# A change to a kernel

A Trainium2 kernel in raw Bass. Each change is traced through the code before it is run; then its result is given, and at the end why.

## The inputs

From the reference program:

~~~python
D_MODEL = 1024
BATCH = 1
SEQ = 2048
DEPTH = 1
DEC_BATCH = 8
DEC_SEQ = 4
PAST_LEN = 2048
PAGE_SIZE = 128
W_GROUP = D_MODEL // 4
D_MIX = 4 * W_GROUP
N_HEADS = 4
HEAD_DIM = W_GROUP // N_HEADS
N_IN_COLS = 9 * W_GROUP
CONV_A = 4
CONV_B = 3
RGLRU_C = 8.0
POOL_WINDOWS = (2, 4, 8, 16)
POOL_BUF = max(POOL_WINDOWS) - 1
POOL_GROUP = W_GROUP // len(POOL_WINDOWS)
D_FF = 4 * D_MODEL
Q_BLOCK = 128
SB_BIAS_INIT = -7.0
ALPHA = (2.0 * DEPTH) ** 0.25
BETA = (8.0 * DEPTH) ** -0.25
LN_EPS = 1e-5
kernel_name = "hybrid_parallel_heads_decode_step"
~~~

The reference program's inputs, by name, type and shape:

~~~text
x_prompt: float32 [1, 2048, 1024]
x_sample: float32 [8, 4, 1024]
cache_k: float32 [1, 160, 128, 4, 64]
cache_v: float32 [1, 160, 128, 4, 64]
state_rglru_h: float32 [1, 8, 256]
state_conv_a: float32 [1, 8, 3, 256]
state_conv_b: float32 [1, 8, 2, 256]
state_pool: float32 [1, 8, 15, 256]
page_table: int32 [8, 16]
ln_in_g: float32 [1024]
ln_in_b: float32 [1024]
w_in: float32 [1, 1024, 2304]
conv_a_w: float32 [1, 4, 256]
conv_a_b: float32 [1, 256]
lru_wa: float32 [1, 4, 64, 64]
lru_ba: float32 [1, 256]
lru_wx: float32 [1, 4, 64, 64]
lru_bx: float32 [1, 256]
lru_lambda: float32 [1, 256]
conv_b_w: float32 [1, 3, 256]
sb_bias: float32 [1, 4]
pool_w: float32 [1, 4, 64, 64]
pool_scale: float32 [1, 256]
w_out: float32 [1, 1024, 1024]
ln1_g: float32 [1, 1024]
ln1_b: float32 [1, 1024]
w_ff1: float32 [1, 1024, 4096]
w_ff2: float32 [1, 4096, 1024]
ln2_g: float32 [1, 1024]
ln2_b: float32 [1, 1024]
~~~

## The kernel

This version passes the check below. Parts that the changes do not touch are left out, as marked.

~~~python
from contextlib import ExitStack, contextmanager
import numpy as np
import concourse.bass as bass
from concourse import mybir
F32 = mybir.dt.float32
F32R = mybir.dt.float32r
I32 = mybir.dt.int32
ACT = mybir.ActivationFunctionType
ALU = mybir.AluOpType
P = 128
D = 1024
KT = D // P
SEQ = 2048
DECB, DECT = 8, 4
SMP = DECB * DECT
TOK = SEQ + SMP
BLK = 416
NB = TOK // BLK
ROW = 104
NR = BLK // ROW
NC_IN = 18
FT = 32
HF = FT // 2
# ... lines 24 to 39 left out
PAST = NPG * PAGE
RING = 4
# ... lines 42 to 44 left out
CHW = 512
ALPHA = 2.0 ** 0.25
EPS = 1e-5
# ... lines 48 to 57 left out
NATB = NR * NB
# ... lines 59 to 74 left out
def step_at(n):
    if n < KT:
        return "out", 0, 0, n
    if n < PRE:
        return "late", 0, 0, n - KT
    b, r = divmod(n - PRE, STEPS_B)
    if r < 48:
        q, i = divmod(r, 16)
        return ("up", b, q, i) if i < KT else ("down", b, q, i - KT)
    if r < 56:
        return "up", b, 3, r - 48
    if b < NB - 1 and r < 64:
        return "out", b + 1, 0, r - 56
    return "down", b, 3, r % 8
def tile_at(n):
    kind, b, q, i = step_at(n)
    if kind == "out":
        return NC_IN + i
# ... lines 93 to 101 left out
STEPS_B = FT + FT + KT
PRE = KT + 2
N_STEPS = PRE + NB * STEPS_B - KT
# ... lines 105 to 120 left out
FIN = NC_IN - GRP
P_STEPS = [(p, b) for b in range(NB) for p in range(GRP)]
P_STEPS += [(p, b) for p in range(GRP, FIN) for b in range(NB)]
P_STEPS += [(p, b) for b in range(NB) for p in range(FIN, NC_IN) if b < NB - 1 or p < NC_IN - 2]
N_P = len(P_STEPS)
# ... lines 126 to 128 left out
STORES = [16 * len(range(u, N_P, STG)) for u in range(STG)]
# ... lines 130 to 152 left out
    return [tau] if 0 <= tau < ALONE else []
V_AT_STEP = {78: 0, 81: 1, 83: 2}
V_AT_SLOT = {24: 3, 40: 4, 60: 5, 80: 6, 110: 7}
def v_made(h, a):
    return 2 * a + h // 2
# ... lines 158 to 163 stand in the diff
    return v, i, CHW if a < c else (i + 1) * P, a == c
def build(nc, x_all, w_all, pvec, lnp, rows2, gates_a, gates_x, poolw, sbh, sbr, masks, ident_d, ck, cv, ptab,
          st_h, st_a, st_b, st_p, y_out, kv_out, so_out):
    ctx = ExitStack()
    with ctx:
        def sb(name, shape, dt=F32, stack=ctx):
            return stack.enter_context(nc.sbuf_tensor(name, shape, dt))
        def sem(name):
            return ctx.enter_context(nc.semaphore(name))
        proj_d = nc.dram_tensor("proj_scratch", (NC_IN, P, TOK), F32, kind="Internal").ap()
# ... lines 174 to 176 left out
        PS = ctx.enter_context(nc.psum_tensor("PS", [P, 8, 512], F32))
        ident = sb("ident", [P, P])
        raw = sb("w_raw", [P, 2, KT * P])
        wh = sb("w_hi", [P, 2, KT * P], F32R)
        wl = sb("w_lo", [P, 2, KT * P], F32R)
# ... lines 182 to 187 left out
        bn = sb("bn", [P, 4, 2, 6])
        mv = sb("mv", [P, 4, 2])
        var = sb("var", [P, 4])
        std = sb("std", [P, 4])
        rstd = sb("rstd", [P, 4])
# ... lines 193 to 197 left out
        with ExitStack() as e1:
# ... lines 199 to 201 left out
            with ExitStack() as f:
# ... lines 203 to 206 left out
                rows_a = sb("rows_a", [P, NR, D], F32, f)
# ... lines 208 to 227 left out
        with ExitStack() as e1:
            sb("x2_and_x3", [P, 2, 2, KT, BLK], F32, e1)
            rows_b = sb("rows_b", [P, NR, D], F32, e1)
# ... lines 231 to 241 left out
        def wp_hi(p):
            if p >= NC_IN:
                return w_hi(p - NC_IN)
            return wh[:, p_slot(p), :] if p_slot(p) < 2 else whp[p_slot(p) - 2][:, :]
        def wp_lo(p):
            if p >= NC_IN:
                return w_lo(p - NC_IN)
            return wl[:, p_slot(p), :] if p_slot(p) < 2 else wlp[p_slot(p) - 2][:, :]
        with ExitStack() as e:
# ... lines 251 to 253 left out
            acc = sb("mlp_sum", [P, KT, BLK], F32, e)
            hh = sb("h_hi", [P, KT, BLK], F32R, e)
            hl = sb("h_lo", [P, KT, BLK], F32R, e)
# ... lines 257 to 288 left out
            gb2 = sb("gb2", [P, 2, D], F32, e)
# ... lines 290 to 293 left out
            with ExitStack() as e3:
                nat3 = sb("nat3", [P, NR, D], F32, e3)
# ... lines 296 to 299 left out
        def w_hi(n):
            return wh[:, n % 3 - 1, :] if n % 3 else whc[:, :]
        def w_lo(n):
            return wl[:, n % 3 - 1, :] if n % 3 else wlc[:, :]
        s_const = sem("const_in")
        s_raw = [sem("raw_in0"), sem("raw_in1")]
        s_wh, s_wl = sem("w_hi_made"), sem("w_lo_made")
        s_xin, s_t1st = [sem("xin_in_a"), sem("xin_in_b")], [sem(f"x1_stored{n}") for n in range(4)]
        s_ve, s_std, s_nmr = sem("var_made"), sem("std_made"), sem("nmr_made")
        s_nat, s_natv = sem("tile_normalised"), sem("tile_normalised_by_vector")
# ... lines 310 to 348 left out
        s_afree = sem("a_pair_used")
        s_yh, s_yl = sem("y_hi_made"), sem("y_lo_made")
        s_step, s_oev, s_ft = sem("step_done"), sem("outproj_evacuated"), sem("forward_transposed")
        s_r, s_hf, s_hh, s_hl = sem("relu_made"), sem("h_full_made"), sem("h_hi_made"), sem("h_lo_made")
        s_fev = sem("mlp_evacuated")
# ... lines 354 to 361 stand in the diff
            if b == NB - 1 and k < 2:
                for n in (2, 3):
                    eng.wait_ge(s_t1st[n], 16 * (NB - 1))
            if b == NB - 1 and i >= 2:
                eng.wait_ge(s_t1st[i - 2], 16 * NB)
                eng.wait_ge(other, b * KT + k - 3)
            elif b:
# ... lines 369 to 373 left out
        def page_loads(eng, u):
            m = u % 32
            src = ck if u < 32 else cv
# ... lines 377 to 381 left out
            for g, page in enumerate(ids):
                eng.dma_start(pg[:, u % RING, g * 2 * P:(g + 1) * 2 * P], src[bass.ds(page, 1)].rearrange("o p n -> p (o n)")).then_inc(
# ... lines 384 to 387 left out
            def up(self, ins):
                ins.then_inc(self.sem, 1)
                self.n += 1
            def sync(self):
                wait_apart(self.eng, self.sem, self.base + self.n)
# ... lines 393 to 405 left out
        def _(sp):
            n_const = [0]
            def const(dst, src):
                sp.dma_start(dst, src).then_inc(s_const, 16)
                n_const[0] += 16
            def load_raw(p):
                if p >= 2:
                    sp.wait_ge(s_wl, p - 1)
                sp.dma_start(raw[:, p % 2, :], w_all[AT[PORD[p]] if p < NC_IN else p]).then_inc(s_raw[p % 2], 16)
# ... lines 415 to 465 left out
            for c in range(2):
                for n, src in enumerate((gates_a, gates_x, poolw)):
                    for h in range(2):
                        const(gsel[HD * h:HD * h + HD, c, n, HD * h:HD * h + HD], src[2 * c + h])
            assert n_const[0] == CONST_ALL
            def load_weights(n):
                sp.wait_ge(s_wl, n + (NC_IN - 1))
# ... lines 473 to 529 left out
            def cols(b):
                return slice(b * BLK, (b + 1) * BLK)
            def load_x1(b):
                if b:
                    sp.wait_ge(s_fev, (b - 1) * FT + KT)
                sp.dma_start(xr[:, :, :], x1_d[:, :, cols(b)].rearrange("k p t -> p k t")).then_inc(s_x1in, 16)
            def load_y(b):
# ... lines 537 to 542 left out
                for k in (0, 6):
                    w = 4 if k == 0 else 2
                    sp.dma_start(yin[:, k:k + w, :], y_d[k:k + w, :, cols(b)].rearrange("k p t -> p k t")).then_inc(s_yin, 16)
            def load_y_attention(b):
# ... lines 547 to 549 left out
                sp.dma_start(yin[:, 4:6, :], y_d[4:6, :, cols(b)].rearrange("k p t -> p k t")).then_inc(s_yin2, 16)
            def store_row(b, j):
                sp.wait_ge(s_row, b * NR + j + 1)
                sp.dma_start(y_out[b * BLK + j * ROW:b * BLK + (j + 1) * ROW], nat3[0:ROW, j, :]).then_inc(s_out, 16)
            def sample_inputs():
                sp.wait_ge(s_yc_st, 16 * CH * NH)
                sp.wait_ge(s_pt, 16)
                for c in range(2):
                    for n, src in enumerate((proj_d[AT[Q, c]], kv_out[c], kv_out[2 + c])):
                        sp.dma_start(kqs[:, 2 * n + c, :], src[:, SEQ:TOK]).then_inc(s_kqs, 16)
# ... lines 560 to 564 left out
            for j in range((NB - 1) * GRP, N_P):
# ... lines 566 to 594 left out
            sp.dma_start(gb2[:, :, :], rows2).then_inc(s_gb, 16)
            for n in range(N_STEPS):
# ... lines 597 to 608 left out
                if n + 4 < N_STEPS:
# ... lines 610 to 622 left out
                        load_y_attention(b + 1)
                if b == 3:
                    if r == 0:
                        sample_inputs()
                    if r == 51:
# ... lines 628 to 637 stand in the diff
        def _(pe):
            def turn_back(b, k):
                if k == 0:
                    pe.wait_ge(s_nat, NR * (b + 1))
                    pe.wait_ge(s_natv, 2 * (b + 1))
# ... lines 643 to 648 left out
            def project(j, amid=(), turned=()):
                p, b = P_STEPS[j]
                pe.wait_ge(s_wl, p + 1)
# ... lines 652 to 654 left out
                for k in range(KT):
# ... lines 656 to 664 left out
                    w_h, w_l = wp_hi(p)[:, k * P:(k + 1) * P], wp_lo(p)[:, k * P:(k + 1) * P]
                    pe.matmul(out, w_h, x_hi(b)[:, k, :], start=(k == 0), stop=False)
                    pe.matmul(out, w_h, x_lo(b)[:, k, :], start=False, stop=False)
                    ins = pe.matmul(out, w_l, x_hi(b)[:, k, :], start=False, stop=(k == KT - 1))
# ... lines 669 to 739 left out
            def attention_paused(done):
                pe.wait_ge(s_sn, min(done, N_UNITS))
                pe.wait_ge(s_wtl, min(done - 2, N_UNITS))
                pe.wait_ge(s_vlo, v_tiles_done(done))
# ... lines 744 to 834 left out
            def free_bank(n):
                kind, b, q, i = step_at(n)
                if kind == "up":
                    pe.wait_ge(s_r, b * FT + q * KT + i + 1)
                elif kind == "down":
                    pe.wait_ge(s_fev, b * FT + q * KT + i + 1)
                elif kind == "late":
                    pe.wait_ge(s_lev, i + 1)
                else:
                    pe.wait_ge(s_oev, b * KT + i + 1)
            def dense(n, groups=range(KT)):
                kind, b, q, i = step_at(n)
                if 0 in groups:
                    pe.wait_ge(s_wl, n + (NC_IN + 1))
                    if n >= 3:
                        free_bank(n - 3)
                    else:
                        pe.wait_ge(s_ev1, N_P - 2 + n)
                order = KORD if kind == "out" or (kind == "up" and q == 3 and i == KT - 1) else range(KT)
                mh_, ml_ = (hh, hl) if kind == "down" else (ah, al)
                if kind == "late":
                    mh_, ml_ = x_hi(NB - 1), x_lo(NB - 1)
                out = PS[:, (N_P + n) % 3, 0:BLK]
                for g in groups:
# ... lines 859 to 861 left out
                    if n == KT and g == 2:
                        pe.wait_ge(s_oev, KT)
                        second_half(xr, 0)
                    if n == KT + 1 and g == 4:
                        norm1_back(0, range(4))
                    if i == 0:
                        if kind == "down":
                            pe.wait_ge(s_hl, b * FT + q * KT + k + 1)
                        elif kind == "up" and q == 0:
                            pe.wait_ge(s_xl, (NB + b) * KT + k + 1)
                        elif kind == "out" and g % 2 == 0:
                            pe.wait_ge(s_yl, b * 4 + g // 2 + 1)
                    w_h, w_l = w_hi(n)[:, k * P:(k + 1) * P], w_lo(n)[:, k * P:(k + 1) * P]
                    pe.matmul(out, w_h, mh_[:, k, :], start=(g == 0), stop=False)
                    pe.matmul(out, w_h, ml_[:, k, :], start=False, stop=False)
                    ins = pe.matmul(out, w_l, mh_[:, k, :], start=False, stop=(g == KT - 1))
                    if kind == "up" and q == 3 and i == KT - 1 and b < NB - 1 and g in (1, 3, 5):
# ... lines 879 to 884 stand in the diff
                    ins = pe.transpose(PS[0:ROW, bank, (k % 4) * P:(k % 4 + 1) * P], src[:, k, j * ROW:(j + 1) * ROW], ident[:, :])
                ins.then_inc(s_ft, 1)
            def first_half(src):
                for j in range(NR):
# ... lines 889 to 896 stand in the diff
                    ins.then_inc(s_ft, 1)
            def norm1_row(b, j):
                if j == 0:
                    pe.wait_ge(s_oev, (b + 1) * KT)
                    if b == NB - 1:
                        pe.wait_ge(s_yse, 4)
                if j >= 2:
                    pe.wait_ge(s_nat, NATB + b * NR + j - 1)
                forward(xr, 0, j, 0)
            def norm1_back(b, ks):
                for k in ks:
                    if b == 0 and k < 4:
                        pe.wait_ge(s_natd, NR)
                        pe.wait_ge(s_nat, NATB + k + 1)
                    if b and k == 0:
                        pe.wait_ge(s_nat, NATB + b * NR + NR)
                    if k >= 4:
                        pe.wait_ge(s_xfd if k % 2 else s_xfa, XFB + b * 4 + (k - 4) // 2 + 1)
                    for j in range(NR):
                        ins = pe.transpose(PS[:, 4 + k % 4, j * ROW:(j + 1) * ROW], nat3[0:ROW, j, k * P:(k + 1) * P],
                                           ident[0:ROW, 0:ROW])
                    ins.then_inc(s_bt, 1)
            def norm2_row(b, j):
                if j == 0:
                    pe.wait_ge(s_fev, (b + 1) * FT)
                if j >= 2:
                    pe.wait_ge(s_row, b * NR + j - 1)
                forward(acc, 0, j, 0)
            pe.wait_ge(s_const, CONST_ALL)
            for j in range(NB * GRP, N_P):
# ... lines 927 to 936 left out
            for n in range(N_STEPS):
# ... lines 938 to 944 left out
                if n == N_STEPS - 3:
                    pe.wait_ge(s_fev, NB * FT - 4)
                    first_half(acc)
                if b >= 0:
# ... lines 949 to 959 left out
                    if b >= 1 and r == 8:
                        pe.wait_ge(s_row, b * NR)
                    if b == 3:
                        sample(r, 0)
                if n in SLOT_AT:
                    attention(SLOT_AT[n])
                if n == 0:
# ... lines 967 to 976 stand in the diff
            def split_hi(p):
                act.wait_ge(s_raw[p % 2], 16 * (p // 2 + 1))
                if p >= 4:
                    act.wait_ge(s_pst, last_p_step(freed_by(p)) + 1)
                if p == FIN + 1:
                    act.wait_ge(s_mst[0], 16 * 2 * NB)
                act.activation(wp_hi(p), raw[:, p % 2, :], ACT.Copy).then_inc(s_wh, 1)
            def norm(src, dst, j, col):
                act.activation(dst, src, ACT.Identity, bias=nmr[0:ROW, col:col + 1], scale=rstd[0:ROW, col:col + 1]).then_inc(s_nat, 1)
            def block_std(b):
                act.wait_ge(s_ve, b + 1)
                act.activation(std[0:ROW, :], var[0:ROW, :], ACT.Sqrt).then_inc(s_std, 1)
            def block_norm(b):
                act.wait_ge(s_nmr, b + 1)
                for j in (0, 2):
                    row = x_rows(b)[0:ROW, j, :]
                    act.activation(row, row, ACT.Identity, bias=nmr[0:ROW, j:j + 1], scale=rstd[0:ROW, j:j + 1]).then_inc(s_nat, 2)
# ... lines 994 to 1010 left out
            act.activation(std[0:ROW, :], gsel[0:ROW, 0, 0, 0:NR], ACT.Sqrt).then_inc(s_root, 1)
# ... lines 1012 to 1037 left out
            def a_act(n):
# ... lines 1039 to 1048 left out
                act.activation(aq[:, :], ar[:, :], ACT.Sqrt)
# ... lines 1050 to 1069 left out
            def sigmoids(t):
# ... lines 1071 to 1073 left out
                if t == 0:
                    act.wait_ge(s_pst, P_AT[NC_IN - 1, 1] + 1)
# ... lines 1076 to 1108 left out
            def hi_ahead(n):
                if n >= N_STEPS:
# ... lines 1111 to 1113 left out
                act.wait_ge(s_raw[n % 2], 16 * (NC_IN // 2 + 1 + n // 2))
                act.activation(w_hi(n), raw[:, n % 2, :], ACT.Copy).then_inc(s_wh, 1)
            def hidden(n):
# ... lines 1117 to 1123 left out
                act.activation(hf[:, f % 2, :], PS[:, (N_P + n) % 3, 0:BLK], ACT.Relu).then_inc(s_r, 1)
# ... lines 1125 to 1127 left out
                act.activation(hh[:, i, :], hf[:, f % 2, :], ACT.Copy).then_inc(s_hh, 1)
            def late_out(i):
                act.wait_ge(s_step, KT + i + 1)
                act.activation(stage[:, i, :], PS[:, (N_P + KT + i) % 3, 0:BLK], ACT.Copy).then_inc(s_lev, 1)
# ... lines 1132 to 1140 left out
            def row_std(e):
                j = e % NR
                act.wait_ge(s_ve, NB + e + 1)
                act.activation(std[0:ROW, j:j + 1], var[0:ROW, j:j + 1], ACT.Sqrt).then_inc(s_std, 1)
# ... lines 1145 to 1151 left out
            def half_copies(done):
                for j in range(NR):
                    act.wait_ge(s_fh, done + j + 1)
                    act.activation(nat3[0:ROW, j, 0:512], PS[0:ROW, 4 + j, :], ACT.Copy).then_inc(s_fc, 1)
            def half_norms(e, n1):
                act.wait_ge(s_ve, NB + e + NR)
                act.activation(std[0:ROW, :], var[0:ROW, :], ACT.Sqrt).then_inc(s_std, NR)
                act.wait_ge(s_nmr, NB + n1 + NR)
                for j in range(NR):
                    norm(PS[0:ROW, 4 + j, :], nat3[0:ROW, j, 512:D], j, j)
            def norm1_rows(b, js):
# ... lines 1163 to 1165 left out
                for j in js:
# ... lines 1167 to 1190 left out
            def sample_sigmoids(c):
                act.wait_ge(s_zadd, 2 if c < 0 else 4 + 2 * c)
                cols = slice(PAST, PAST + SMP) if c < 0 else slice(c * CHW, (c + 1) * CHW)
                w = SMP if c < 0 else CHW
                act.activation(sS[:, cols], zS[:, 0:w], ACT.Sigmoid, bias=bias_h[:, NH:NH + 1], scale=HD ** -0.5)
                act.activation(nS[:, cols], zS[:, 0:w], ACT.Sigmoid, bias=nbias_h[:, NH:NH + 1], scale=-HD ** -0.5).then_inc(s_sns, 1)
            def pages_hi(u):
                if u < 32:
                    act.wait_ge(s_ktr, u + 1)
                    src = PS[:, 4 + 2 * (u % 2):6 + 2 * (u % 2), :].rearrange("p a b -> p (a b)")
                else:
                    act.wait_ge(s_pg[u % RING], 64 * (u // RING + 1))
                    src = pg[:, u % RING, :]
                if u >= 2:
                    act.wait_ge(s_used, u - 1)
                act.activation(ghl[:, u % 2, 0, :], src, ACT.Copy).then_inc(s_ghi, 1)
# ... lines 1207 to 1238 left out
            for j in range((NB - 1) * GRP, N_P):
# ... lines 1240 to 1257 left out
                if j >= N_P - 3:
                    split_y(0, j - (N_P - 3))
# ... lines 1260 to 1265 left out
            for n in range(N_STEPS + 1):
# ... lines 1267 to 1269 left out
                if n and step_at(n - 1)[0] == "up":
                    hidden(n - 1)
                if n and step_at(n - 1)[0] == "late":
# ... lines 1273 to 1280 left out
                if n == KT - 3:
                    act.wait_ge(s_yl, 4)
                    half_copies(0)
                    act.activation(std[0:ROW, :], ident[0:ROW, 0:NR], ACT.Sqrt).then_inc(s_root, 1)
                    wait_apart(act, s_root, 2)
                if n == KT:
                    half_norms(0, 0)
# ... lines 1288 to 1291 left out
                if n == N_STEPS - 3:
                    act.wait_ge(s_out, 16 * NR * (NB - 1))
                    half_copies(NR)
                if b >= 0 and n < N_STEPS:
                    if b < NB - 1 and r == 55:
                        for g in range(3):
                            split_y(b + 1, g)
                    if b < NB - 1 and r in (65, 67):
                        norm1_rows(b + 1, (r - 65, r - 64))
                    if b < NB - 1 and r in (69, 70, 71):
                        norm1_back(b + 1, (2 * r - 138, 2 * r - 137))
                    if b >= 1 and r == 0:
# ... lines 1304 to 1310 stand in the diff
            def split_lo(p):
                dve.wait_ge(s_wh, p + 1)
                dve.tensor_tensor(wp_lo(p), raw[:, p % 2, :], wp_hi(p).bitcast(F32), ALU.subtract).then_inc(s_wl, 1)
            def block_var(b):
                if b:
                    dve.wait_ge(s_xin[b % 2], 16 * NR * (b // 2 + b % 2))
                for j in range(NR):
                    if b == 0:
                        dve.wait_ge(s_xr0[j], 16)
                    for h in range(2):
                        ins = dve.bn_stats(bn[0:ROW, j, h, :], x_rows(b)[0:ROW, j, h * 512:(h + 1) * 512])
# ... lines 1322 to 1325 left out
                for j in range(NR):
                    ins = dve.bn_aggr(mv[0:ROW, j, :], bn[0:ROW, j, :, :])
                own.up(ins)
                own.sync()
                if b:
                    dve.wait_ge(s_std, b)
                dve.tensor_scalar(var[0:ROW, :], mv[0:ROW, :, 1], EPS, None, ALU.add).then_inc(s_ve, 1)
            def block_nmr(b):
                dve.wait_ge(s_std, b + 1)
                if b:
                    dve.wait_ge(s_nat, NR * b)
                own.up(dve.reciprocal(rstd[0:ROW, :], std[0:ROW, :]))
                own.sync()
                dve.scalar_tensor_tensor(out=nmr[0:ROW, :], in0=mv[0:ROW, :, 0], scalar=-1.0, in1=rstd[0:ROW, :], op0=ALU.mult,
                                         op1=ALU.mult).then_inc(s_nmr, 1)
                dve.wait_ge(s_nmr, b + 1)
                for j in (1, 3):
                    row = x_rows(b)[0:ROW, j, :]
                    dve.tensor_scalar(row, row, rstd[0:ROW, j:j + 1], nmr[0:ROW, j:j + 1], ALU.mult, ALU.add).then_inc(s_natv, 1)
            def block_back(b, ks):
                for k in ks:
                    if k % 2:
                        dve.wait_ge(s_bt, b * KT + k + 1)
                        place_free(dve, s_xh, b, k)
                        dve.tensor_scalar(x_full(b, k), PS[:, 4 + k % 4, 0:BLK], ln_gb[:, 0, k:k + 1], ln_gb[:, 1, k:k + 1],
                                          ALU.mult, ALU.add).then_inc(s_xfd, 1)
                        for d in (k - 1, k):
                            dve.wait_ge(s_xh, b * KT + d + 1)
                            dve.tensor_tensor(x_lo(b)[:, d, :], x_full(b, d), x_hi(b)[:, d, :].bitcast(F32), ALU.subtract).then_inc(s_xl, 1)
# ... lines 1355 to 1388 left out
            dve.tensor_scalar(L(2), L(1), 1.0, None, ALU.add).then_inc(s_lam, 1)
            dve.wait_ge(s_lam, 2)
            op(dve.tensor_scalar(L(5), L(2), -1.0, None, ALU.add))
            op(dve.tensor_scalar(L(6), L(5), 0.0, None, ALU.is_equal))
            op(dve.tensor_tensor(L(5), L(5), L(6), ALU.add))
            op(dve.reciprocal(L(5), L(5)))
            dve.wait_ge(s_act, 2)
            op(dve.tensor_tensor(L(5), L(5), L(3), ALU.mult))
            op(dve.tensor_tensor(L(5), L(5), L(6), ALU.add))
            op(dve.tensor_tensor(L(5), L(5), L(1), ALU.mult))
            op(dve.scalar_tensor_tensor(out=L(5), in0=L(4), scalar=0.0, in1=L(5), op0=ALU.max, op1=ALU.add))
# ... lines 1400 to 1404 left out
            def conv(dst, src, b, c, col, taps, halo, bias):
                n0 = parts(b)
                for j in range(taps):
                    pairs = [(dst[:, 0:n0], src[:, j:j + n0])]
                    if b == NB - 1:
                        pairs.append((dst[:, n0:BLK].rearrange("p (b t) -> p b t", b=DECB),
                                      ext_at(src, halo)[:, :, j:j + DECT]))
                    for d_, s_ in pairs:
                        if j == 0:
                            own.up(dve.tensor_scalar(d_, s_, pv[:, c, col:col + 1], bias, ALU.mult, ALU.add))
                        else:
                            own.up(dve.scalar_tensor_tensor(out=d_, in0=s_, scalar=pv[:, c, col + j:col + j + 1], in1=d_,
                                                            op0=ALU.mult, op1=ALU.add))
                    own.sync()
            def collect(c, at, src, halo):
                own.up(dve.tensor_copy(so[:, c, at:at + halo], src[:, LASTW:LASTW + halo]))
                own.up(dve.tensor_copy(so[:, c, at + halo:at + halo * (1 + DECB)].rearrange("p (b t) -> p b t", b=DECB),
                                       ext_at(src, halo)[:, :, DECT:]))
# ... lines 1423 to 1434 left out
            def a_rest(n):
# ... lines 1436 to 1440 left out
                op(dve.scalar_tensor_tensor(out=aq[:, :], in0=at[:, :], scalar=1.0, in1=aq[:, :], op0=ALU.add, op1=ALU.mult))
                op(dve.tensor_tensor(aq[:, :], aq[:, :], ai[:, :], ALU.mult))
                first = ah_[:, (n + 1) % 2, BLK - 1:BLK] if b else 0.0
                own.up(dve.tensor_tensor_scan(h[:, 0:n0], at[:, 0:n0], aq[:, 0:n0], first, ALU.mult, ALU.add))
                if b == NB - 1:
                    dve.wait_ge(s_hin, 32)
                    for d in range(DECB):
                        ts = slice(n0 + d * DECT, n0 + (d + 1) * DECT)
                        own.up(dve.tensor_tensor_scan(h[:, ts], at[:, ts], aq[:, ts], hs[:, c, d:d + 1], ALU.mult, ALU.add))
# ... lines 1450 to 1473 left out
            def d_mix(n):
# ... lines 1475 to 1490 left out
                every, low, high = slice(0, P), slice(0, HD), slice(HD, P)
# ... lines 1492 to 1500 left out
                for rows, t in ((low, d1), (high, d2)):
                    own.up(dve.scalar_tensor_tensor(out=d5[rows, 0:n0], in0=t[rows, BUFP:BUFP + n0], scalar=pv[rows, c, PINV:PINV + 1],
                                                    in1=x[rows, BUFP:BUFP + n0], op0=ALU.mult, op1=ALU.subtract))
                    if b == NB - 1:
                        own.up(dve.scalar_tensor_tensor(out=d5[rows, n0:BLK].rearrange("p (b t) -> p b t", b=DECB),
                                                        in0=ext_at(t, BUFP)[rows][:, :, BUFP:], scalar=pv[rows, c, PINV:PINV + 1],
                                                        in1=ext_at(x, BUFP)[rows][:, :, BUFP:], op0=ALU.mult, op1=ALU.subtract))
                own.sync()
                if b == 0:
# ... lines 1510 to 1513 left out
                    op(dve.tensor_tensor(d5[:, 0:16], d5[:, 0:16], x[:, BUFP:BUFP + 16], ALU.subtract))
                dve.sem_inc(s_dmean, 1)
            def round_q(w):
                dve.wait_ge(s_qhi, w + 1)
                dve.tensor_tensor(qs[HD:P, w % 2, :], qst[HD:P, :], qs[HD:P, w % 2, :].bitcast(F32), ALU.subtract).then_inc(s_qlo, 1)
            def round_k(v):
                dve.wait_ge(s_khi, v + 1)
                dve.tensor_tensor(khl[:, v % 2, 1, :], kst[:, :], khl[:, v % 2, 0, :].bitcast(F32), ALU.subtract).then_inc(s_klo, 1)
            def round_v(m):
                dve.wait_ge(s_vhi, m + 1)
                dve.tensor_tensor(vmk[:, :, :, HD:P], PS[:, 4, :].rearrange("p (j h d) -> p h j d", h=2, d=HD),
                                  vmk[:, :, :, 0:HD].bitcast(F32), ALU.subtract).then_inc(s_vlo, 1)
# ... lines 1526 to 1538 left out
            def round_w(t):
# ... lines 1540 to 1542 left out
                dve.tensor_tensor(wtl[:, 0:nj, i * P:(i + 1) * P], PS[:, 5 + 2 * (t % 2), 0:w].rearrange("p (j q) -> p j q", q=P),
                                  wth[:, 0:nj, i * P:(i + 1) * P].bitcast(F32), ALU.subtract).then_inc(s_wtl, 1)
            def head(w):
# ... lines 1546 to 1548 left out
                dve.tensor_tensor(ych[:, :], ytm[:, :], PS[0:HD, 3, :], ALU.add).then_inc(s_yc, 1)
# ... lines 1550 to 1562 left out
            def lo_ahead(n):
                if n >= N_STEPS:
                    return
                dve.wait_ge(s_wh, n + (NC_IN + 1))
                dve.tensor_tensor(w_lo(n), raw[:, n % 2, :], w_hi(n).bitcast(F32), ALU.subtract).then_inc(s_wl, 1)
            def result(n):
                kind, b, q, o = step_at(n)
                dve.wait_ge(s_step, n + 1)
                ps = PS[:, (N_P + n) % 3, 0:BLK]
                if kind == "out":
                    if o == 0:
                        dve.wait_ge(s_x1in, 16 * (b + 1))
                    dve.scalar_tensor_tensor(out=xr[:, o, :], in0=xr[:, o, :], scalar=ALPHA, in1=ps, op0=ALU.mult,
                                             op1=ALU.add).then_inc(s_oev, 1)
                elif q == 0:
                    if o == 0 and b:
                        dve.wait_ge(s_ft, NR * (2 * b + 1))
                    dve.scalar_tensor_tensor(out=acc[:, o, :], in0=xr[:, o, :], scalar=ALPHA, in1=ps, op0=ALU.mult,
                                             op1=ALU.add).then_inc(s_fev, 1)
                else:
                    dve.tensor_tensor(acc[:, o, :], acc[:, o, :], ps, ALU.add).then_inc(s_fev, 1)
            def hidden_lo(n):
                kind, b, q, i = step_at(n)
                f = b * FT + q * KT + i
                dve.wait_ge(s_hh, f + 1)
                dve.tensor_tensor(hl[:, i, :], hf[:, f % 2, :], hh[:, i, :].bitcast(F32), ALU.subtract).then_inc(s_hl, 1)
            def split_y(b, g):
                k = KORD[2 * g]
                dve.wait_ge(s_yh, b * 4 + g + 1)
                dve.tensor_tensor(al[:, k:k + 2, :], yin[:, k:k + 2, :], ah[:, k:k + 2, :].bitcast(F32), ALU.subtract).then_inc(s_yl, 1)
            def row_var(e):
                j = e % NR
                dve.wait_ge(s_ft, e + 1)
                bank = 4 + 2 * (j % 2)
                for h in range(2):
                    ins = dve.bn_stats(bn[0:ROW, j, h, :], PS[0:ROW, bank + h, :])
                op(ins)
                op(dve.bn_aggr(mv[0:ROW, j, :], bn[0:ROW, j, :, :]))
                dve.tensor_scalar(var[0:ROW, j:j + 1], mv[0:ROW, j, 1:2], EPS, None, ALU.add).then_inc(s_ve, 1)
            def row_rstd(e):
                j = e % NR
                dve.wait_ge(s_std, NB + e + 1)
                op(dve.reciprocal(rstd[0:ROW, j:j + 1], std[0:ROW, j:j + 1]))
            def half_stats(done):
                for j in range(NR):
                    dve.wait_ge(s_fc, done + j + 1)
                    own.up(dve.bn_stats(bn[0:ROW, j, 0, :], nat3[0:ROW, j, 0:512]))
            def half_rstd(e):
                for j in range(NR):
                    dve.wait_ge(s_ft, e + j + 1)
                    own.up(dve.bn_stats(bn[0:ROW, j, 1, :], PS[0:ROW, 4 + j, :]))
                own.sync()
                for j in range(NR):
                    own.up(dve.bn_aggr(mv[0:ROW, j, :], bn[0:ROW, j, :, :]))
                own.sync()
                dve.tensor_scalar(var[0:ROW, :], mv[0:ROW, :, 1], EPS, None, ALU.add).then_inc(s_ve, NR)
                dve.wait_ge(s_std, NB + e + NR)
                op(dve.reciprocal(rstd[0:ROW, :], std[0:ROW, :]))
            def half_nmr(n1):
                dve.scalar_tensor_tensor(out=nmr[0:ROW, :], in0=mv[0:ROW, :, 0], scalar=-1.0, in1=rstd[0:ROW, :], op0=ALU.mult,
                                         op1=ALU.mult).then_inc(s_nmr, NR)
                dve.wait_ge(s_nmr, NB + n1 + NR)
            def norm1_halves():
                half_rstd(0)
                half_nmr(0)
# ... lines 1628 to 1650 stand in the diff
                    row_var(e + j)
                for j in js:
                    row_rstd(e + j)
                    dve.scalar_tensor_tensor(out=nmr[0:ROW, j:j + 1], in0=mv[0:ROW, j, 0:1], scalar=-1.0,
                                             in1=rstd[0:ROW, j:j + 1], op0=ALU.mult, op1=ALU.mult).then_inc(s_nmr, 1)
            def norm1_back(b, ks):
                for k in ks:
                    if k % 2:
                        dve.wait_ge(s_bt, (NB + b) * KT + k + 1)
                        dve.tensor_scalar(xr[:, k, :], PS[:, 4 + k % 4, 0:BLK], ln_gb[:, 2, k:k + 1], ln_gb[:, 3, k:k + 1],
                                          ALU.mult, ALU.add).then_inc(s_xfd, 1)
                for k in ks:
                    dve.wait_ge(s_xh, (NB + b) * KT + k + 1)
                    dve.tensor_tensor(al[:, k, :], xr[:, k, :], ah[:, k, :].bitcast(F32), ALU.subtract).then_inc(s_xl, 1)
            def norm2_row(b, j):
# ... lines 1666 to 1669 left out
                row = nat3[0:ROW, j, :]
                if b == 0 and j == 0:
                    dve.wait_ge(s_gb, 16)
                op(dve.scalar_tensor_tensor(out=row, in0=PS[0:ROW, bank:bank + 2, :].rearrange("p a b -> p (a b)"),
                                            scalar=mv[0:ROW, j, 0:1], in1=gb2[0:ROW, 0, :], op0=ALU.subtract, op1=ALU.mult))
                dve.scalar_tensor_tensor(out=row, in0=row, scalar=rstd[0:ROW, j:j + 1], in1=gb2[0:ROW, 1, :], op0=ALU.mult,
                                         op1=ALU.add).then_inc(s_row, 1)
            def sample_new(part):
# ... lines 1678 to 1680 left out
                def window(half, h, part):
                    rows = slice(HD * (h % 2), HD * (h % 2) + HD)
                    a = (2 * 4 * half + h // 2) * P + h * DECT + HD * (half ^ part)
                    return qw[rows, a:a + 4 * 272].rearrange("p (b s) -> p b s", s=272)[:, :, 0:DECT]
                def q_rows(half, h):
                    rows = slice(HD * (h % 2), HD * (h % 2) + HD)
# ... lines 1687 to 1692 left out
                if part == 2:
                    for half in range(2):
                        for h in range(NH):
                            dve.tensor_tensor(window(half, h, 1), q_rows(half, h), window(half, h, 0).bitcast(F32), ALU.subtract).then_inc(s_qw, 1)
                    op(dve.tensor_copy(knw[:, 0, :, :], kqs[:, 2:4, :]))
                    dve.tensor_tensor(knw[:, 1, :, :], kqs[:, 2:4, :], knw[:, 0, :, :].bitcast(F32), ALU.subtract).then_inc(s_kn, 1)
                    ones = ident[:, :].rearrange("p (b h q s) -> p h q b s", b=4, h=2, q=2)
                    own.up(dve.tensor_tensor(sel[:, :, :, :], ones[:, 0], ones[:, 1], ALU.add))
            def v_new_lo():
                dve.wait_ge(s_vnh, 1)
                dve.tensor_tensor(vnw[:, 1, :], PS[0:SMP, 4, 0:2 * P], vnw[:, 0, :].bitcast(F32), ALU.subtract).then_inc(s_vnl, 1)
            def z_add(e):
                half = e % 2
                rows = slice(HD * half, HD * half + HD)
# ... lines 1707 to 1711 left out
                dve.tensor_tensor(zS[rows, 0:w], zlow[rows, 0:w], PS[rows, 3, at_:at_ + w], ALU.add).then_inc(s_zadd, 1)
            def pages_lo(u):
                dve.wait_ge(s_ghi, u + 1)
                src = PS[:, 4 + 2 * (u % 2):6 + 2 * (u % 2), :].rearrange("p a b -> p (a b)") if u < 32 else pg[:, u % RING, :]
                dve.tensor_tensor(ghl[:, u % 2, 1, :], src, ghl[:, u % 2, 0, :].bitcast(F32), ALU.subtract).then_inc(s_glo, 1)
            def sample_scan(k):
                dve.wait_ge(s_sns, 5)
                first, last = (3 - k) * CHW, (4 - k) * CHW if k else PAST + SMP
                if k == 0:
                    new = slice(PAST, PAST + SMP)
# ... lines 1722 to 1725 left out
                    op(dve.scalar_tensor_tensor(out=nS[:, new], in0=nS[:, new], scalar=-1.0, in1=bm, op0=ALU.add, op1=ALU.mult))
                    op(dve.tensor_scalar(nS[:, new], nS[:, new], 1.0, None, ALU.add))
# ... lines 1728 to 1730 left out
            def sample_w_lo(k):
                dve.wait_ge(s_wsh, k + 1)
                if k == 0:
                    own.up(dve.tensor_tensor(wnw[:, :, 16:32], PS[0:SMP, 5, 0:P].rearrange("p (b r) -> p b r", r=16),
                                             wnw[:, :, 0:16].bitcast(F32), ALU.subtract))
                t = 4 * (3 - k)
                dve.tensor_tensor(wsp[:, t:t + 4, :, 16:32], PS[:, 4 + 2 * (k % 2), :].rearrange("p (j b r) -> p j b r", b=DECB, r=16),
                                  wsp[:, t:t + 4, :, 0:16].bitcast(F32), ALU.subtract).then_inc(s_wsl, 1)
            def sample_result():
                dve.wait_ge(s_ysel, 2)
                for h in range(NH):
                    rows = slice(HD * (h % 2), HD * (h % 2) + HD)
                    src = PS[rows, 5, 64 * (h // 2):64 * (h // 2) + DECB * 8].rearrange("p (b s) -> p b s", s=8)
                    src = src[:, :, DECT * (h % 2):DECT * (h % 2) + DECT]
                    dve.tensor_copy(ycs[rows, h // 2, :].rearrange("p (b t) -> p b t", b=DECB), src).then_inc(s_yse, 1)
# ... lines 1746 to 1766 left out
            for j in range(NB * GRP + 1, N_P):
# ... lines 1768 to 1790 left out
                if j >= N_P - 3:
                    split_y(0, j - (N_P - 3))
            lo_ahead(2)
            split_y(0, 3)
            for n in range(N_STEPS + 1):
                tau = SLOT_AT.get(n, -1)
# ... lines 1797 to 1803 stand in the diff
                if n and step_at(n - 1)[0] == "up":
                    hidden_lo(n - 1)
                if b == 3:
                    sample(r)
                if n:
                    lo_ahead(n + 2)
# ... lines 1810 to 1822 left out
                if n == N_STEPS - 3:
                    half_stats(NR)
                if b >= 0 and n < N_STEPS:
                    if b < NB - 1 and r == 55:
                        for g in range(3):
                            split_y(b + 1, g)
                    if b < NB - 1 and r in (65, 67):
                        norm1_rows(b + 1, (r - 65, r - 64))
                    if b < NB - 1 and r in (69, 70, 71):
                        norm1_back(b + 1, (2 * r - 138, 2 * r - 137))
                    if b >= 1 and r == 0:
# ... lines 1834 to 1840 stand in the diff
            rows16 = bmask[:, :, :]
            pool.affine_select(out=rows16, in_=rows16, compare_op=ALU.is_ge, fill=0.0, base=0, pattern=[[-16, DECB], [0, DECT]],
                               channel_multiplier=1).then_inc(s_bm, 1)
            pool.wait_ge(s_bm, 2)
            pool.affine_select(out=rows16, in_=rows16, compare_op=ALU.is_ge, fill=0.0, base=15, pattern=[[16, DECB], [0, DECT]],
# ... lines 1846 to 1855 left out
            def span(b, halo):
                return slice(b * BLK - (halo if b else 0), min((b + 1) * BLK, SEQ))
# ... lines 1858 to 1894 left out
            def put(row, n, src, made, which):
                c, b = divmod(n, NB)
                pool.wait_ge(made, n + 1)
                pool.dma_start(y_d[row + c, :, b * BLK:(b + 1) * BLK], src).then_inc(s_mst[which], 16)
            for j in range(NB * GRP, N_P):
# ... lines 1900 to 1927 left out
                    pool.wait_ge(s_scan2, t - 3)
                    pool.tensor_copy(nP[:, t % 5, w:w + 1], nP[:, (t - 4) % 5, 0:1]).then_inc(s_car, 1)
            pool.wait_ge(s_pt, 16)
            pool.wait_ge(s_bt, NB * KT + 4 * KT)
            pool.wait_ge(s_out, 16 * NR * 3)
# ... lines 1933 to 1943 stand in the diff
def _channels(a):
    a = np.moveaxis(a, -1, 0)
    return np.ascontiguousarray(a.reshape((2, P) + a.shape[1:]))
def kernel(**inputs):
    import concourse.bacc as bacc
    from concourse.bass_utils import run_bass_kernel_spmd
    f = {k: np.asarray(v) for k, v in inputs.items()}
    w_in = _tiles(f["w_in"][0], 1, NC_IN)[[2 * g + c for g, c in ORDER]]
    w_o, w_1 = _tiles(f["w_out"][0], 1, KT), _tiles(f["w_ff1"][0], 1, FT)
# ... lines 1953 to 1961 left out
    rows2 = np.broadcast_to(np.stack([f["ln2_g"][0], f["ln2_b"][0]]), (P, 2, D))
# ... lines 1963 to 1968 left out
    arrays = {
        "x_all": np.concatenate([f["x_prompt"].reshape(SEQ, D), f["x_sample"].reshape(SMP, D)]),
# ... lines 1971 to 1981 left out
    outs = {"y_out": (TOK, D), "kv_out": (4, P, TOK), "so_out": (P, 2, SO_N)}
# ... lines 1983 to 2001 left out
    return (y[:SEQ].reshape(1, SEQ, D), y[SEQ:].reshape(DECB, DECT, D), prompt(kv[0]), prompt(kv[1]), sample(kv[0]), sample(kv[1]),
            h_p.reshape(1, 1, 2 * P), h_s.reshape(1, DECB, 2 * P), a_p, a_s, b_p, b_s, p_p, p_s)
~~~

## The check

Each version is built for the chip and then run in the instruction-level simulator with its race detector on. The run must end, and the outputs must be finite and agree with the reference within bounds. A version can fail by a data race, a semaphore race, a deadlock, NaN or inf, wrong values, a read of memory that it has not written, or a refusal by the build. The simulator fills memory that was never written with NaN and refuses most reads of bytes that still belong to an earlier tile.

## Change 1, to the kernel above

~~~diff
--- before.py
+++ after.py
@@ -158,6 +158,10 @@
 def v_tiles_done(tau):
     return len(V_AT_STEP) + len([t for t in V_AT_SLOT if t < tau])
 TOPS = [t for t in range(N_UNITS) if SETS[t // 4][0] == SETS[t // 4][2]]
+def last_bank(half, m):
+    if half == 0:
+        return (N_P + N_STEPS - 3 + m) % 3
+    return last_bank(0, m - 1) if m else 3
 def unit(t):
     v, i = divmod(t, 4)
     c, h, a = SETS[v]
@@ -354,8 +358,9 @@
         s_xfa, s_xfd = sem("x_full_even_made"), sem("x_full_odd_made")
         s_row, s_out, s_so = sem("row_scaled"), sem("y_stored"), sem("state_stored")
         s_fh, s_fc, s_natd = sem("first_half_transposed"), sem("first_half_copied"), sem("first_half_normalised")
-        s_gain, s_row2 = sem("second_half_gained"), sem("second_half_scaled")
+        s_row2 = sem("last_half_rows_scaled")
         s_gb = sem("gb_in")
+        s_hstep, s_hev = sem("token_half_done"), sem("token_half_summed")
         s_lev, s_late = sem("late_evacuated"), sem("late_stored")
         def place_free(eng, other, b, k):
             i = k // 2
@@ -628,10 +633,10 @@
                         sp.wait_ge(s_yse, 4)
                         for c in range(2):
                             sp.dma_start(y_d[4 + c, :, SEQ:TOK], ycs[:, c, :]).then_inc(s_yst, 16)
-            for half, made, n in ((0, s_row, (NB - 1) * NR), (1, s_row2, 0)):
-                for j in range(NR):
+            for j in range(NR):
+                for half in range(2):
                     at = (NB - 1) * BLK + j * ROW
-                    sp.wait_ge(made, n + j + 1)
+                    sp.wait_ge(s_row2, 2 * j + half + 1)
                     sp.dma_start(y_out[at:at + ROW, half * 512:half * 512 + 512], nat3[0:ROW, j, half * 512:half * 512 + 512]).then_inc(s_out, 16)
             sp.wait_ge(s_out, 16 * NR * (NB + 1))
         @block.tensor
@@ -879,6 +884,25 @@
                         ins.then_inc(s_afree, 1)
                 if KT - 1 in groups:
                     ins.then_inc(s_step, 1)
+            def last_tiles(half):
+                for m in range(3):
+                    n = N_STEPS - 3 + m
+                    if half == 0:
+                        pe.wait_ge(s_wl, n + (NC_IN + 1))
+                        free_bank(n - 3)
+                    cols = slice(2 * ROW * half, 2 * ROW * half + 2 * ROW)
+                    if half and m:
+                        pe.wait_ge(s_hev, m)
+                    out = PS[:, last_bank(half, m), cols]
+                    for k in range(KT):
+                        if half and m == 0 and k == KT // 2:
+                            pe.wait_ge(s_hev, 3)
+                            second_half(acc, NR, (0, 1))
+                        w_h, w_l = w_hi(n)[:, k * P:(k + 1) * P], w_lo(n)[:, k * P:(k + 1) * P]
+                        pe.matmul(out, w_h, hh[:, k, cols], start=(k == 0), stop=False)
+                        pe.matmul(out, w_h, hl[:, k, cols], start=False, stop=False)
+                        ins = pe.matmul(out, w_l, hh[:, k, cols], start=False, stop=(k == KT - 1))
+                    ins.then_inc(s_hstep, 1)
             def forward(src, e, j, lnb):
                 for k in range(KT):
                     bank = 4 + 2 * (j % 2) + k // 4
@@ -889,8 +913,8 @@
                     for k in range(4):
                         ins = pe.transpose(PS[0:ROW, 4 + j, k * P:(k + 1) * P], src[:, k, j * ROW:(j + 1) * ROW], ident[:, :])
                     ins.then_inc(s_fh, 1)
-            def second_half(src, done):
-                for j in range(NR):
+            def second_half(src, done, js=range(NR)):
+                for j in js:
                     pe.wait_ge(s_fc, done + j + 1)
                     for k in range(4):
                         ins = pe.transpose(PS[0:ROW, 4 + j, k * P:(k + 1) * P], src[:, 4 + k, j * ROW:(j + 1) * ROW], ident[:, :])
@@ -967,10 +991,12 @@
                     for groups in (range(6), range(6, KT)):
                         for m in range(3):
                             dense(m, groups)
-                elif n > 2:
+                elif 2 < n < N_STEPS - 3:
                     dense(n)
-            pe.wait_ge(s_fev, NB * FT)
-            second_half(acc, NR)
+            last_tiles(0)
+            last_tiles(1)
+            pe.wait_ge(s_hev, 6)
+            second_half(acc, NR, (2, 3))
         @block.scalar
         def _(act):
             own = Tally(act, s_act)
@@ -1304,7 +1330,9 @@
                         norm1_back(b, (6, 7))
                     if b >= 1 and r in ROWS2:
                         norm2_std(b - 1, ROWS2.index(r))
-            half_norms(NR * (2 * NB - 1), NB * NR)
+            for js in ((0, 1), (2, 3)):
+                act.wait_ge(s_ve, NB + NR * (2 * NB - 1) + js[1] + 1)
+                act.activation(std[0:ROW, js[0]:js[1] + 1], var[0:ROW, js[0]:js[1] + 1], ACT.Sqrt).then_inc(s_std, 2)
         @block.vector
         def _(dve):
             own = Tally(dve, s_dve)
@@ -1628,23 +1656,41 @@
                 for j in range(NR):
                     row = nat3[0:ROW, j, 0:512]
                     dve.tensor_scalar(row, row, rstd[0:ROW, j:j + 1], nmr[0:ROW, j:j + 1], ALU.mult, ALU.add).then_inc(s_natd, 1)
-            def norm2_halves():
-                half_rstd(NR * (2 * NB - 1))
-                half_nmr(NB * NR)
-                for js in ((0, 1), (2, 3)):
-                    for j in js:
-                        row = nat3[0:ROW, j, 0:512]
-                        own.up(dve.scalar_tensor_tensor(out=row, in0=row, scalar=mv[0:ROW, j, 0:1], in1=gb2[0:ROW, 0, 0:512],
-                                                        op0=ALU.subtract, op1=ALU.mult))
-                    own.sync()
-                    for j in js:
-                        row = nat3[0:ROW, j, 0:512]
-                        dve.scalar_tensor_tensor(out=row, in0=row, scalar=rstd[0:ROW, j:j + 1], in1=gb2[0:ROW, 1, 0:512],
-                                                 op0=ALU.mult, op1=ALU.add).then_inc(s_row, 1)
-                for j in range(NR):
-                    row = nat3[0:ROW, j, 512:D]
-                    dve.wait_ge(s_gain, j + 1)
-                    dve.tensor_tensor(row, row, gb2[0:ROW, 1, 512:D], ALU.add).then_inc(s_row2, 1)
+            def token_half(half, m):
+                cols = slice(2 * ROW * half, 2 * ROW * half + 2 * ROW)
+                dve.wait_ge(s_hstep, 3 * half + m + 1)
+                dve.tensor_tensor(acc[:, KT - 3 + m, cols], acc[:, KT - 3 + m, cols], PS[:, last_bank(half, m), cols],
+                                  ALU.add).then_inc(s_hev, 1)
+            def last_rows(js, between):
+                e = NR * (2 * NB - 1)
+                two = slice(js[0], js[1] + 1)
+                for j in js:
+                    dve.wait_ge(s_ft, e + j + 1)
+                    own.up(dve.bn_stats(bn[0:ROW, j, 1, :], PS[0:ROW, 4 + j, :]))
+                own.sync()
+                for j in js:
+                    own.up(dve.bn_aggr(mv[0:ROW, j, :], bn[0:ROW, j, :, :]))
+                own.sync()
+                dve.tensor_scalar(var[0:ROW, two], mv[0:ROW, two, 1], EPS, None, ALU.add).then_inc(s_ve, 2)
+                for j in js:
+                    for half in range(2):
+                        row = nat3[0:ROW, j, half * 512:half * 512 + 512]
+                        src = PS[0:ROW, 4 + j, :] if half else row
+                        own.up(dve.scalar_tensor_tensor(out=row, in0=src, scalar=mv[0:ROW, j, 0:1],
+                                                        in1=gb2[0:ROW, 0, half * 512:half * 512 + 512], op0=ALU.subtract, op1=ALU.mult))
+                for m in between:
+                    token_half(1, m)
+                dve.wait_ge(s_std, NB + e + js[1] + 1)
+                own.up(dve.reciprocal(rstd[0:ROW, two], std[0:ROW, two]))
+                own.sync()
+                for j in js:
+                    for half in range(2):
+                        row = nat3[0:ROW, j, half * 512:half * 512 + 512]
+                        dve.scalar_tensor_tensor(out=row, in0=row, scalar=rstd[0:ROW, j:j + 1],
+                                                 in1=gb2[0:ROW, 1, half * 512:half * 512 + 512], op0=ALU.mult,
+                                                 op1=ALU.add).then_inc(s_row2, 1)
+                    if between and j == js[0]:
+                        token_half(1, 2)
             def norm1_rows(b, js):
                 e = NR * max(0, 2 * b - 1)
                 for j in js:
@@ -1797,7 +1843,7 @@
                 b, r = divmod(n - PRE, STEPS_B)
                 if 0 <= b < NB - 1 and r == 56:
                     split_y(b + 1, 3)
-                if n and step_at(n - 1)[0] in ("out", "down"):
+                if n and n - 1 < N_STEPS - 3 and step_at(n - 1)[0] in ("out", "down"):
                     result(n - 1)
                 if 1 <= tau < N_UNITS + 1:
                     scan(tau - 1)
@@ -1834,7 +1880,10 @@
                         norm1_back(b, (6, 7))
                     if b >= 1 and r in ROWS2:
                         norm2_row(b - 1, ROWS2.index(r))
-            norm2_halves()
+            for m in range(3):
+                token_half(0, m)
+            last_rows((0, 1), (0, 1))
+            last_rows((2, 3), ())
         @block.gpsimd
         def _(pool):
             pool.wait_ge(s_bm, 1)
@@ -1933,11 +1982,6 @@
             pool.wait_ge(s_yl, 16)
             for u in range(1, SUNITS, 2):
                 page_loads(pool, u)
-            pool.wait_ge(s_gb, 16)
-            for j in range(NR):
-                row = nat3[0:ROW, j, 512:D]
-                pool.wait_ge(s_nat, NATB + NB * NR + j + 1)
-                pool.tensor_tensor(row, row, gb2[0:ROW, 0, 512:D], ALU.mult).then_inc(s_gain, 1)
 def _tiles(w, rows, cols):
     a = w.reshape(rows, KT, P, cols, P)
     return a.transpose(3, 0, 2, 1, 4).reshape(cols * rows, P, KT * P)
~~~

### Trace

1. The hunks, in order.
 - `last_bank(half, m)` is new: half 0 takes the rotating bank of step N_STEPS-3+m. Half 1 takes bank 3, then last_bank(0,0), then last_bank(0,1).
 - Semaphores: `s_gain` goes, `s_row2` is relabelled, `s_hstep` and `s_hev` are new.
 - SP: the last eight stores wait on `s_row2` at 2j+half+1.
 - PE: `last_tiles` is new, `second_half` takes `js`, `dense` stops before N_STEPS-3, and the wait `s_fev >= NB*FT` goes.
 - ACT: the final `half_norms` becomes two pair Sqrts.
 - DVE: `norm2_halves` becomes `token_half` and `last_rows`, and `result` skips the last three steps.
 - Pool: the gain multiplies and their waits on `s_gb` and `s_nat` go.

2. Which steps are cut? NB = 2080/416 = 5, STEPS_B = 72, PRE = 10, N_STEPS = 10+360-8 = 362. Steps 359, 360, 361 have b=4 and r=61, 62, 63, so they are "down", q=3, i=5, 6, 7. `token_half` writes `acc[:, KT - 3 + m, cols]`, which is 5, 6, 7. The columns are 0:208 and 208:416, together BLK. This matches.

3. Do the new matmuls have their operands? In `dense`, the `s_hl` waits come at i == 0. Step 354 (r=56) waits for all eight k at q=3, and `last_tiles` follows on PE. Weights are covered by `pe.wait_ge(s_wl, n + (NC_IN + 1))` in half 0. Half 1 rereads slots n%3 of the last three tiles. `hi_ahead` returns at n >= N_STEPS, so no later weight overwrites them.

4. Are the half-0 banks free? `free_bank(n - 3)` for m=0..2 asks `s_fev` for 128+24+i+1 with i=2, 3, 4, giving 155, 156, 157. `result(358)` still runs at DVE trip n=359, because 358 < 359, so `s_fev` ends at 157 = NB*FT-3. The printed waits need no more than 157, since the one for 160 was removed.

5. Does any printed wait need the missing `s_step` increments? `s_step` ends at 359. `result` stops at n=358 and needs 359. The `late_out` waits are early. The slot wait in `hi_ahead` is left out. Reusing the slot of tile 361 requires only step 358 to have finished, but the line itself is not visible.

6. Half-1 banks. Bank 3, columns 208:416: the printed readers are `head` and `z_add`, both on DVE. PE waited on `s_yse >= 4` in `norm1_row(4, 0)`. Those increments come from `sample_result`, later in the DVE stream than the last `z_add`, whose values it needs through the sigmoids and scan. Printed block-4 work uses rotating banks and 4 to 7, so bank 3 is idle. For m=1 and m=2, the banks were read by `token_half(0,0)` and `token_half(0,1)`. PE has already passed `s_hev >= 3` at m=0, k=4, so start=True there clears bits over data already consumed. No other group is open in those banks.

7. Does the transpose inside an open group harm it? At half 1, m=0, k=4, `second_half(acc, NR, (0, 1))` writes banks 4 and 5, while the group is in bank 3. The Trainium skill's PSUM page makes the cleared region one 2 KiB bank by quadrants, so bank 3's bits survive. The transposes read `acc` k=4..7, tokens 0:208. Slice 4 is covered by `s_fev >= 157` at m=2, and slices 5..7 by `s_hev >= 3`. Banks 4 and 5 were released by `s_fc >= NR+j+1`.

8. Do PE and DVE deadlock? PE issues half 0, giving `s_hstep` 1..3. DVE sums three, giving `s_hev` 3. PE transposes rows 0 and 1, taking `s_ft` from 36 to 38. DVE waits for e+1 and e+2 with e = 4*9 = 36, so 37 and 38. PE finishes half 1 with `s_hstep` 4, 5, 6, needing only `s_hev` 1 and 2, already met. DVE takes 4 and 5 in `between`, and 6 after row 0, because `between` is the nonempty tuple (0, 1). Then `s_hev` = 6 and PE transposes rows 2 and 3, giving `s_ft` 39 and 40. The second `last_rows` waits for these. The chain has no cycle.

9. Statistics counts. Before the tail `s_ve` and `s_std` stand at NB+36 = 41. DVE adds 2 to `s_ve`, reaching 43, and ACT waits for 5+36+1+1 = 43. ACT adds 2 to `s_std`, and DVE waits for 43. The second pair uses 45 on both. ACT's second Sqrt writes std[2:4] only, and DVE's reciprocals read matching pairs.

10. Same-engine dependencies on DVE, where the Trainium skill's VectorE page says the drain does not protect a read after a write. bn_stats, then bn_aggr, then var each have `own.sync()` between. `half_stats` results in bn[..., 0, :] were recorded with `own.up`, so the first sync covers them. The gain products use `own.up`, the reciprocal too, and one `own.sync()` precedes the final scale-and-add. The gain ops read mv after the second sync. `token_half` rereads acc slices last written in q=2. The PE bank wait on that `s_fev`, followed by the DVE wait on later PE steps, orders them.

11. Do `acc` accesses collide? `token_half(1, m)` writes columns 208:416, and PE transposes j=0, 1 from columns 0:208. These are disjoint. Rows 2 and 3 wait for `s_hev >= 6`.

12. nat3 after the Pool and ACT removals. Half 0 of a row is copied by ACT, and DVE saw `s_fc` in `half_stats`. Half 1 now gets its first write of this block from DVE, reading bank 4+j. Could a store of block 3 still be reading those bytes? ACT waits `s_out >= 16*NR*(NB-1)` before `half_copies(NR)`, and DVE waits on `s_fc` after that, so the order passes through ACT. gb2 was waited for on DVE at `s_gb` in `norm2_row(0, 0)`, so the Pool wait is not needed by DVE.

13. PSUM overlap: DVE reads banks 4, 5 or 3 while PE writes the rotating banks or 6, 7. ACT's copies of 6 and 7 ended before `second_half` by `s_fc`. Each DVE op has one PSUM tensor input. Operands start at partition 0. Offsets 208*4 = 832 bytes are aligned, 208 columns fit one bank, and the matmul pairs keep F32R on both sides.

14. Stores: DVE increments `s_row2` in the order j, half, giving 1..8, and SP waits 2j+half+1 in that order. `s_out` totals 256+128 = 384 = 16*4*6. One net semaphore is added; no SBUF is.

15. Arithmetic: (row-mean)*gain, then *rstd plus bias, is the same LayerNorm as the `norm2_row` form, on both halves, and `nmr` is not needed. The eps goes in before the Sqrt.

16. Weighing: no fault was found. The riskiest new access is the half-1 matmul into bank 3, closed by the `s_yse >= 4` wait in `norm1_row`. Next is the mid-group transposition, closed by `pe.wait_ge(s_hev, 3)`. Residual risk lies in left-out waits on `s_step`, or unseen users of bank 3. The forecast is that the version passes.

Verdict before the run: it passes the check (chance of passing: 87 in 100).

### Result

The version passed the check. It also gave the right result on a Trainium2 chip.

## Why change 1 passed

A near version failed with a data race:

~~~text
PsumBankConflict: PSUM bank conflict (core 0): PE WRITE(PS) and the earlier DVE READ(PS) both use PSUM bank 0, partitions 0-31, and nothing orders them: the earlier instruction is DVE instruction #2153 and engine PE is only synchronized with DVE instructions through #2148.
Prior Instruction I-29202 : DVE TensorTensor wait:S[token_half_done]>=1 out=[dt.float32@mlp_sum_set+2080:[[3328, 128], [1, 208]]] in=[dt.float32@mlp_sum_set+2080:[[3328, 128], [1, 208]], dt.float32@PS_set:[[4096, 128], [1, 208]]] op=AluOpType.add  update:S[token_half_summed]++1
[cut]
~~~

From that version to this one:

~~~diff
--- before.py
+++ after.py
@@ -159,4 +159,8 @@
     return len(V_AT_STEP) + len([t for t in V_AT_SLOT if t < tau])
 TOPS = [t for t in range(N_UNITS) if SETS[t // 4][0] == SETS[t // 4][2]]
+def last_bank(half, m):
+    if half == 0:
+        return (N_P + N_STEPS - 3 + m) % 3
+    return last_bank(0, m - 1) if m else 3
 def unit(t):
     v, i = divmod(t, 4)
@@ -888,5 +892,7 @@
                         free_bank(n - 3)
                     cols = slice(2 * ROW * half, 2 * ROW * half + 2 * ROW)
-                    out = PS[:, (N_P + n) % 3, cols]
+                    if half and m:
+                        pe.wait_ge(s_hev, m)
+                    out = PS[:, last_bank(half, m), cols]
                     for k in range(KT):
                         if half and m == 0 and k == KT // 2:
@@ -1652,8 +1658,7 @@
                     dve.tensor_scalar(row, row, rstd[0:ROW, j:j + 1], nmr[0:ROW, j:j + 1], ALU.mult, ALU.add).then_inc(s_natd, 1)
             def token_half(half, m):
-                n = N_STEPS - 3 + m
                 cols = slice(2 * ROW * half, 2 * ROW * half + 2 * ROW)
                 dve.wait_ge(s_hstep, 3 * half + m + 1)
-                dve.tensor_tensor(acc[:, KT - 3 + m, cols], acc[:, KT - 3 + m, cols], PS[:, (N_P + n) % 3, cols],
+                dve.tensor_tensor(acc[:, KT - 3 + m, cols], acc[:, KT - 3 + m, cols], PS[:, last_bank(half, m), cols],
                                   ALU.add).then_inc(s_hev, 1)
             def last_rows(js, between):
~~~

The weak point is the start of the second token half. After its half-0 groups PE goes straight on, and its first `s_hev` wait of 3 comes only at `k == KT // 2`. Meanwhile DVE may still be reading the half-0 sums. N_P is 88 and N_STEPS 362, so half 0 uses banks 0, 1, 2. `return last_bank(0, m - 1) if m else 3` gives half 1 banks 3, 0, 1.

The near version used `PS[:, (N_P + n) % 3, cols]` in both halves, so half 1's first group returned to bank 0 at columns 208:416. The message's DVE instruction waits for `token_half_done` >= 1 and accesses `mlp_sum` at +2080 = 5*416: it is `token_half(0, 0)`, reading bank 0, columns 0:208. The PE write is not identified individually; it is likely half 1, m=0, before k=4. Disjoint columns do not help. The message checks bank and partitions, and the Trainium skill's PSUM page says disjoint columns of one bank and quadrant still collide.

Bank 3 removes that pair. Its earlier DVE readers are ordered by `pe.wait_ge(s_yse, 4)`. Returns to banks 0 and 1 follow `pe.wait_ge(s_hev, 3)` inside m=0, which already covers the added `pe.wait_ge(s_hev, m)`. DVE uses the same `last_bank`, so it reads the right sums.

The trace in hindsight. Step 6 decided it: bank 3 is idle, and banks 0 and 1 are reused only after `s_hev >= 3`. Step 13 is false in "DVE reads banks 4, 5 or 3 while PE writes the rotating banks or 6, 7". `token_half(0, m)` reads banks 0, 1, 2 while PE may write bank 3, and `token_half(1, 1)` and `token_half(1, 2)` read banks 0 and 1. The first of these overlaps is the one that bank 3 makes safe, and no step says so. The slot wait in `hi_ahead` (step 5) and unseen users of bank 3 (step 16) rested on left-out lines; the passing simulator run reported no fault there, and the chip run gave right values.

To carry over. When a tile's columns are split so that PE starts the second part while DVE drains the first, check the PSUM bank and quadrant of each part, not its columns: the next PE write needs another bank or quadrant, or to be ordered after the DVE read, for example by a wait before its first matmul.
